# Slot tag of the gathered token rows in the overflow loop of the first expert layer (`moe_rows`)

A Trainium2 kernel in Tile, reviewed for correctness before it was run.

## The reference

~~~python
import math
import jax, jax.numpy as jnp
from jax import lax
import numpy as np
D_MODEL = 1024
BATCH = 1
SEQ = 256
DEPTH = 2
GRID_W = 64
CTX_LEN = 256
WIN_H = 8
WIN_W = 16
HD_A = 64
H_A = D_MODEL // 2 // HD_A
H_B = 4
DV_B = D_MODEL // 2 // H_B
DK_B = DV_B // 2
MLSTM_CHUNK = 64
HD_C = 128
H_C = D_MODEL // HD_C
KV_C = max(H_C // 4, 1)
Q_BLOCK = 128
ROPE_THETA = 10000.0
N_EXPERTS = 16
N_GROUPS = 4
EXP_PER_GROUP = N_EXPERTS // N_GROUPS
TOP_K = 2
D_FF_EXPERT = D_MODEL // 2
N_EVEN = (DEPTH + 1) // 2
N_ODD = DEPTH // 2
D_MIX = H_A * HD_A + H_B * DV_B
SIZES_EVEN = (H_A * HD_A, H_A * HD_A, H_A * HD_A,
              H_B * DK_B, H_B * DK_B, H_B * DV_B, H_B * DV_B, 4 * H_B)
D_IN_EVEN = sum(SIZES_EVEN)
SIZES_ODD = (H_C * HD_C, KV_C * HD_C, KV_C * HD_C)
D_IN_ODD = sum(SIZES_ODD)
EPS = 1e-6
NEG_BIG = -1e30
kernel_name = "hybrid_natten_mlstm_gqa_moe_prefix"
def rms_norm(x, g):
    xf = x.astype(jnp.float32)
    y = xf * lax.rsqrt(jnp.mean(xf * xf, axis=-1, keepdims=True) + EPS)
    return (y * g.astype(jnp.float32)).astype(x.dtype)
def modulate(x, g, shift, scale):
    return rms_norm(x, g) * (1 + scale) + shift
def split_cols(p, sizes):
    points = [int(s) for s in np.cumsum(sizes)[:-1]]
    return jnp.split(p, points, axis=-1)
def rope_2d_tables(n_tokens, head_dim):
    n_freq = head_dim // 4
    inv_freq = ROPE_THETA ** (-jnp.arange(n_freq, dtype=jnp.float32) / n_freq)
    t = jnp.arange(n_tokens)
    rows = (t // GRID_W).astype(jnp.float32)
    cols = (t % GRID_W).astype(jnp.float32)
    ang = jnp.concatenate([rows[:, None] * inv_freq, cols[:, None] * inv_freq], axis=-1)
    return jnp.cos(ang), jnp.sin(ang)
def apply_rope(x, cos, sin):
    xr = x.astype(jnp.float32).reshape(*x.shape[:-1], -1, 2)
    x0, x1 = xr[..., 0], xr[..., 1]
    c = cos[:, None, :]
    s = sin[:, None, :]
    out = jnp.stack([x0 * c - x1 * s, x0 * s + x1 * c], axis=-1).reshape(x.shape)
    return out.astype(x.dtype)
def block_attention(q, k, v):
    B, S, H, d = q.shape
    kv = k.shape[2]
    G = H // kv
    qb = q.reshape(B, S // Q_BLOCK, Q_BLOCK, kv, G, d).transpose(1, 0, 2, 3, 4, 5)
    def one_block(qi):
        s = jnp.einsum('bqkgd,btkd->bkgqt', qi, k).astype(jnp.float32)
        p = jax.nn.softmax(s, axis=-1).astype(v.dtype)
        return jnp.einsum('bkgqt,btkd->bqkgd', p, v)
    o = lax.map(one_block, qb)
    return o.transpose(1, 0, 2, 3, 4, 5).reshape(B, S, H * d)
def neighbourhood_attention(q, k, v, kc, vc, rpb):
    B, S, H, d = q.shape
    rows = S // GRID_W
    kh = min(WIN_H, rows)
    n_loc = kh * WIN_W
    qg = q.reshape(B, rows, GRID_W, H, d)
    kg = k.reshape(B, rows, GRID_W, H, d)
    vg = v.reshape(B, rows, GRID_W, H, d)
    qcol = np.arange(GRID_W)
    col_start = np.clip(qcol - WIN_W // 2, 0, GRID_W - WIN_W)
    col_idx = col_start[:, None] + np.arange(WIN_W)[None, :]
    dcol = col_idx - qcol[:, None] + (WIN_W - 1)
    def row_block(r):
        r0 = jnp.clip(r - kh // 2, 0, rows - kh)
        q_r = lax.dynamic_index_in_dim(qg, r, axis=1, keepdims=False)
        k_r = lax.dynamic_slice_in_dim(kg, r0, kh, axis=1)
        v_r = lax.dynamic_slice_in_dim(vg, r0, kh, axis=1)
        k_win = k_r[:, :, col_idx]
        v_win = v_r[:, :, col_idx]
        s_loc = jnp.einsum('bqhd,biqjhd->bhqij', q_r, k_win)
        drow = r0 + jnp.arange(kh) - r + (WIN_H - 1)
        bias = rpb[:, drow][:, :, dcol].transpose(0, 2, 1, 3)
        s_loc = s_loc + bias[None].astype(s_loc.dtype)
        s_ctx = jnp.einsum('bqhd,blhd->bhql', q_r, kc)
        s = jnp.concatenate([s_loc.reshape(B, H, GRID_W, n_loc), s_ctx], axis=-1)
        p = jax.nn.softmax(s.astype(jnp.float32), axis=-1).astype(v.dtype)
        p_loc = p[..., :n_loc].reshape(B, H, GRID_W, kh, WIN_W)
        o = jnp.einsum('bhqij,biqjhd->bqhd', p_loc, v_win) + jnp.einsum('bhql,blhd->bqhd', p[..., n_loc:], vc)
        return o
    o = lax.map(row_block, jnp.arange(rows))
    return o.transpose(1, 0, 2, 3, 4).reshape(B, S, H * d)
def mlstm_chunkwise(q, k, v, ig, lf):
    B, H, T, dk = q.shape
    dv = v.shape[-1]
    n_ch = T // MLSTM_CHUNK
    def to_chunks(a):
        return jnp.moveaxis(a.reshape(B, H, n_ch, MLSTM_CHUNK, *a.shape[3:]), 2, 0)
    causal = jnp.tril(jnp.ones((MLSTM_CHUNK, MLSTM_CHUNK), dtype=bool))
    def step(carry, inp):
        C, n, m = carry
        qj, kj, vj, ij, fj = inp
        b = jnp.cumsum(fj, axis=-1)
        a = b + m[..., None]
        Dm = jnp.where(causal, b[..., :, None] - b[..., None, :] + ij[..., None, :], NEG_BIG)
        m_row = jnp.maximum(a, Dm.max(axis=-1))
        w_intra = jnp.exp(Dm - m_row[..., None])
        w_inter = jnp.exp(a - m_row)
        qk = jnp.einsum('bhid,bhjd->bhij', qj, kj) * w_intra
        num = w_inter[..., None] * jnp.einsum('bhvd,bhid->bhiv', C, qj) + jnp.einsum('bhij,bhjv->bhiv', qk, vj)
        den = w_inter * jnp.einsum('bhd,bhid->bhi', n, qj) + qk.sum(axis=-1)
        h = num / jnp.maximum(jnp.abs(den), jnp.exp(-m_row))[..., None]
        bL = b[..., -1]
        g = bL[..., None] - b + ij
        m_new = jnp.maximum(bL + m, g.max(axis=-1))
        w_old = jnp.exp(bL + m - m_new)
        w_tok = jnp.exp(g - m_new[..., None])
        C_new = w_old[..., None, None] * C + jnp.einsum('bhj,bhjv,bhjd->bhvd', w_tok, vj, kj)
        n_new = w_old[..., None] * n + jnp.einsum('bhj,bhjd->bhd', w_tok, kj)
        return (C_new, n_new, m_new), h
    init = (jnp.zeros((B, H, dv, dk), jnp.float32), jnp.zeros((B, H, dk), jnp.float32),
            jnp.full((B, H), NEG_BIG, jnp.float32))
    _, hs = lax.scan(step, init, (to_chunks(q), to_chunks(k), to_chunks(v), to_chunks(ig), to_chunks(lf)))
    return jnp.moveaxis(hs, 0, 2).reshape(B, H, T, dv)
def even_mixer(h_lat, h_ctx, w_in, w_out, na_qg, na_kg, rpb, gate_b, ml_norm_g, need_ctx_out):
    B, S, _ = h_lat.shape
    L = h_ctx.shape[1]
    aq, ak, av, mq, mk, mv, mo, mg = split_cols(h_lat @ w_in, SIZES_EVEN)
    caq, cak, cav, cmq, cmk, cmv, cmo, cmg = split_cols(h_ctx @ w_in, SIZES_EVEN)
    def heads_a(t):
        return t.reshape(B, -1, H_A, HD_A)
    q_a = rms_norm(heads_a(aq), na_qg) * HD_A ** -0.5
    k_a = rms_norm(heads_a(ak), na_kg)
    ck_a = rms_norm(heads_a(cak), na_kg)
    cv_a = heads_a(cav)
    o_a = neighbourhood_attention(q_a, k_a, heads_a(av), ck_a, cv_a, rpb)
    def heads_b(t, dh):
        return jnp.moveaxis(t.reshape(B, -1, H_B, dh), 2, 1).astype(jnp.float32)
    q_m = jnp.concatenate([heads_b(cmq, DK_B), heads_b(mq, DK_B)], axis=2) * DK_B ** -0.5
    k_m = jnp.concatenate([heads_b(cmk, DK_B), heads_b(mk, DK_B)], axis=2)
    v_m = jnp.concatenate([heads_b(cmv, DV_B), heads_b(mv, DV_B)], axis=2)
    gates = jnp.concatenate([cmg, mg], axis=1).astype(jnp.float32) + gate_b.astype(jnp.float32)
    i_f, f_f, i_b, f_b = gates.reshape(B, L + S, 4, H_B).transpose(2, 0, 3, 1)
    def flip(t):
        return jnp.concatenate([t[:, :, :L][:, :, ::-1], t[:, :, L:][:, :, ::-1]], axis=2)
    h_f = mlstm_chunkwise(q_m, k_m, v_m, i_f, jax.nn.log_sigmoid(f_f))
    h_bw = flip(mlstm_chunkwise(flip(q_m), flip(k_m), flip(v_m), flip(i_b), flip(jax.nn.log_sigmoid(f_b))))
    h_m = jnp.moveaxis(h_f + h_bw, 1, 2)
    h_m = rms_norm(h_m, ml_norm_g.reshape(H_B, DV_B)).reshape(B, L + S, H_B * DV_B).astype(h_lat.dtype)
    h_m = h_m * jax.nn.sigmoid(jnp.concatenate([cmo, mo], axis=1))
    out_lat = jnp.concatenate([o_a, h_m[:, L:]], axis=-1) @ w_out
    if not need_ctx_out:
        return out_lat, None
    cq_a = rms_norm(heads_a(caq), na_qg) * HD_A ** -0.5
    co_a = block_attention(cq_a, ck_a, cv_a)
    out_ctx = jnp.concatenate([co_a, h_m[:, :L]], axis=-1) @ w_out
    return out_lat, out_ctx
def odd_mixer(h_lat, h_ctx, w_in, w_out, qg, kg, cos, sin, need_ctx_out):
    B, S, _ = h_lat.shape
    L = h_ctx.shape[1]
    q, k, v = split_cols(h_lat @ w_in, SIZES_ODD)
    q = apply_rope(rms_norm(q.reshape(B, S, H_C, HD_C), qg), cos, sin) * HD_C ** -0.5
    k = apply_rope(rms_norm(k.reshape(B, S, KV_C, HD_C), kg), cos, sin)
    v = v.reshape(B, S, KV_C, HD_C)
    if need_ctx_out:
        cq, ck, cv = split_cols(h_ctx @ w_in, SIZES_ODD)
    else:
        ck, cv = split_cols(h_ctx @ w_in[:, H_C * HD_C:], SIZES_ODD[1:])
    ck = rms_norm(ck.reshape(B, L, KV_C, HD_C), kg)
    cv = cv.reshape(B, L, KV_C, HD_C)
    k_all = jnp.concatenate([ck, k], axis=1)
    v_all = jnp.concatenate([cv, v], axis=1)
    out_lat = block_attention(q, k_all, v_all) @ w_out
    if not need_ctx_out:
        return out_lat, None
    cq = rms_norm(cq.reshape(B, L, H_C, HD_C), qg) * HD_C ** -0.5
    out_ctx = block_attention(cq, ck, cv) @ w_out
    return out_lat, out_ctx
def moe(h, router_w, router_b, w1, w3, w2):
    N = h.shape[0]
    scores = jax.nn.sigmoid((h @ router_w).astype(jnp.float32))
    sel = (scores + router_b.astype(jnp.float32)).reshape(N, N_GROUPS, EXP_PER_GROUP)
    group_score = lax.top_k(sel, TOP_K)[0].sum(axis=-1)
    g_idx = jnp.argmax(group_score, axis=-1)
    sel_in = jnp.take_along_axis(sel, g_idx[:, None, None], axis=1)[:, 0]
    _, local = lax.top_k(sel_in, TOP_K)
    e_idx = g_idx[:, None] * EXP_PER_GROUP + local
    w = jnp.take_along_axis(scores, e_idx, axis=-1)
    w = w / w.sum(axis=-1, keepdims=True)
    comb = (jax.nn.one_hot(e_idx, N_EXPERTS, dtype=jnp.float32) * w[..., None]).sum(axis=1).astype(h.dtype)
    y = jnp.zeros_like(h)
    for e in range(N_EXPERTS):
        y = y + comb[:, e:e + 1] * ((jax.nn.silu(h @ w1[e]) * (h @ w3[e])) @ w2[e])
    return y
def setup_inputs(seed: int = 0) -> dict:
    key = jax.random.key(seed)
    ks = jax.random.split(key, 32)
    D = D_MODEL
    def nrm(k, shape, scale):
        return jax.random.normal(k, shape, jnp.float32) * scale
    i_b = nrm(ks[13], (N_EVEN, 2, H_B), 0.1)
    f_b = 3.0 + 3.0 * jax.random.uniform(ks[14], (N_EVEN, 2, H_B), jnp.float32)
    mlstm_gate_b = jnp.stack([i_b[:, 0], f_b[:, 0], i_b[:, 1], f_b[:, 1]], axis=1).reshape(N_EVEN, 4 * H_B)
    return {
        "x": nrm(ks[0], (BATCH, SEQ, D), 1.0),
        "c": nrm(ks[1], (BATCH, D), 1.0),
        "ctx": nrm(ks[2], (BATCH, CTX_LEN, D), 1.0),
        "c_ctx": nrm(ks[3], (D,), 1.0),
        "ada_w": nrm(ks[4], (DEPTH, D, 6 * D), 0.5 * D ** -0.5),
        "ada_b": nrm(ks[5], (DEPTH, 6 * D), 0.02),
        "norm_mix_g": 1.0 + nrm(ks[6], (DEPTH, D), 0.05),
        "norm_ffn_g": 1.0 + nrm(ks[7], (DEPTH, D), 0.05),
        "even_w_in": nrm(ks[8], (N_EVEN, D, D_IN_EVEN), D ** -0.5),
        "even_w_out": nrm(ks[9], (N_EVEN, D_MIX, D), D_MIX ** -0.5),
        "na_q_norm_g": 1.0 + nrm(ks[10], (N_EVEN, HD_A), 0.05),
        "na_k_norm_g": 1.0 + nrm(ks[11], (N_EVEN, HD_A), 0.05),
        "na_rpb": nrm(ks[12], (N_EVEN, H_A, 2 * WIN_H - 1, 2 * WIN_W - 1), 0.02),
        "mlstm_gate_b": mlstm_gate_b,
        "mlstm_norm_g": 1.0 + nrm(ks[15], (N_EVEN, H_B * DV_B), 0.05),
        "odd_w_in": nrm(ks[16], (N_ODD, D, D_IN_ODD), D ** -0.5),
        "odd_w_out": nrm(ks[17], (N_ODD, H_C * HD_C, D), (H_C * HD_C) ** -0.5),
        "gqa_q_norm_g": 1.0 + nrm(ks[18], (N_ODD, HD_C), 0.05),
        "gqa_k_norm_g": 1.0 + nrm(ks[19], (N_ODD, HD_C), 0.05),
        "router_w": nrm(ks[20], (D, N_EXPERTS), D ** -0.5),
        "router_b": nrm(ks[21], (N_EXPERTS,), 0.01),
        "exp_w1": nrm(ks[22], (DEPTH, N_EXPERTS, D, D_FF_EXPERT), D ** -0.5),
        "exp_w3": nrm(ks[23], (DEPTH, N_EXPERTS, D, D_FF_EXPERT), D ** -0.5),
        "exp_w2": nrm(ks[24], (DEPTH, N_EXPERTS, D_FF_EXPERT, D), D_FF_EXPERT ** -0.5),
    }
def reference(x, c, ctx, c_ctx, ada_w, ada_b, norm_mix_g, norm_ffn_g, even_w_in, even_w_out,
              na_q_norm_g, na_k_norm_g, na_rpb, mlstm_gate_b, mlstm_norm_g, odd_w_in, odd_w_out,
              gqa_q_norm_g, gqa_k_norm_g, router_w, router_b, exp_w1, exp_w3, exp_w2):
    B, S, D = x.shape
    L = ctx.shape[1]
    cos, sin = rope_2d_tables(S, HD_C)
    silu_c = jax.nn.silu(c)
    silu_cc = jax.nn.silu(c_ctx)
    x_lat, x_ctx = x, ctx
    for l in range(DEPTH):
        last = l == DEPTH - 1
        mod_lat = (silu_c @ ada_w[l] + ada_b[l])[:, None, :]
        mod_ctx = (silu_cc @ ada_w[l] + ada_b[l])[None, None, :]
        sh1, sc1, g1, sh2, sc2, g2 = jnp.split(mod_lat, 6, axis=-1)
        csh1, csc1, cg1, csh2, csc2, cg2 = jnp.split(mod_ctx, 6, axis=-1)
        h_lat = modulate(x_lat, norm_mix_g[l], sh1, sc1)
        h_ctx = modulate(x_ctx, norm_mix_g[l], csh1, csc1)
        if l % 2 == 0:
            i = l // 2
            o_lat, o_ctx = even_mixer(h_lat, h_ctx, even_w_in[i], even_w_out[i], na_q_norm_g[i], na_k_norm_g[i],
                                      na_rpb[i], mlstm_gate_b[i], mlstm_norm_g[i], not last)
        else:
            i = l // 2
            o_lat, o_ctx = odd_mixer(h_lat, h_ctx, odd_w_in[i], odd_w_out[i], gqa_q_norm_g[i], gqa_k_norm_g[i],
                                     cos, sin, not last)
        x_lat = x_lat + g1 * o_lat
        h_lat = modulate(x_lat, norm_ffn_g[l], sh2, sc2).reshape(B * S, D)
        if last:
            y_lat = moe(h_lat, router_w, router_b, exp_w1[l], exp_w3[l], exp_w2[l])
        else:
            x_ctx = x_ctx + cg1 * o_ctx
            h_ctx = modulate(x_ctx, norm_ffn_g[l], csh2, csc2).reshape(B * L, D)
            y = moe(jnp.concatenate([h_lat, h_ctx], axis=0), router_w, router_b, exp_w1[l], exp_w3[l], exp_w2[l])
            y_lat = y[:B * S]
            x_ctx = x_ctx + cg2 * y[B * S:].reshape(B, L, D)
        x_lat = x_lat + g2 * y_lat.reshape(B, S, D)
    return x_lat
_drawn_inputs = setup_inputs
def setup_inputs(seed=0):
    import zlib
    import numpy as np
    out = dict(_drawn_inputs(seed))
    spreads = {}
    factors = {'na_q_norm_g': 8.0,
     'na_k_norm_g': 8.0,
     'na_rpb': 31.159,
     'mlstm_norm_g': 3.077,
     'gqa_q_norm_g': 8.0,
     'gqa_k_norm_g': 8.0}
    for name, (base, spread) in spreads.items():
        noise = np.random.default_rng([zlib.crc32(name.encode()), seed]).standard_normal(out[name].shape)
        drawn = base * np.exp(spread * noise) if base else spread * noise
        out[name] = __import__('jax').numpy.asarray(drawn.astype(out[name].dtype))
    for name, factor in factors.items():
        out[name] = (out[name] * factor).astype(out[name].dtype)
    return out
~~~

## The kernel before

This version deadlocked:

~~~text
DeadlockException: Deadlock detected!
Tile hi_3670 (needed by I-3672, InstTensorCopy from kernel.py::235) is waiting for a slot of tag 'hi' (without tag= or offset=, a tile's tag is its name) of pool 'ew0' (bufs=4); all of that tag's slots are held by hi_3366, hi_3370, hi_3621, hi_3625.
Tile xg_3440 (needed by I-3391, BassTileLoopBlock from kernel.py::662) is waiting for a slot of tag 'xg' (without tag= or offset=, a tile's tag is its name) of pool 'ew0' (bufs=4); all of that tag's slots are held by xg_3205, xg_3213, xg_3221, xg_3229.
If the tiles on a line above must be live at the same time, raise bufs= for their tag or give some of them another tag.
  line 1745, in kernel: with _tile.TileContext(nc) as tc:
~~~

Parts that the change does not touch are left out, as marked.

~~~python
import math
from contextlib import ExitStack
import concourse.bass as bass
import concourse.tile as tile
from concourse import mybir
F32 = mybir.dt.float32
F32R = mybir.dt.float32r
I32 = mybir.dt.int32
AF = mybir.ActivationFunctionType
OP = mybir.AluOpType
AX = mybir.AxisListType
PSUM = bass.MemoryType.PSUM
DRAM = bass.MemoryType.DRAM
P = 128
D = 1024
J = D // P
L = 256
S = 256
T = L + S
NB = T // P
H_A, HD_A = 8, 64
H_B, DK_B, DV_B = 4, 64, 128
H_C, HD_C, KV_C = 8, 128, 2
NE = 16
F = 512
EPS = 1e-6
NEG = -1e30
CAP, HALF = 128, 64
FAR = -3000.0
SMALL = (("c", (J, 2)), ("ada_b", (2, 6, J)), ("norm_mix", (2, J)), ("norm_ffn", (2, J)), ("na_q", (1,)), ("na_k", (1,)),
         ("mng", (H_B,)), ("gate_b", (1,)), ("rw", (J, 32)), ("rb", (NE,)), ("gqa", (2,)))
SMALLS = sum(math.prod(d) for _, d in SMALL)
CLR = 2
TA = 4
EARLY = [6,0,0,0,5,0,0,0]
BGA = [2]*4
BGM = [[0,1,0,1]]*4
RING3 = 4
DIRECT = 2
LOOPAT=1
# ... lines 41 to 45 left out
BGP=0
BGQ=0
PRE=2
YS=1
ADP=[0]*8
RINGX=1
PIN=1
XB=4
SQB=2
PBUF=3
YSB=2
ACB=1
AH1=0
XHB=1
RINGB=3
R2AT=1
HLB=4
OHP=0
RING4=2
XS=7
YT=11
R3AT=9
LEAD=4
PSP=()
# ... lines 70 to 75 left out
def _model(tc, nc, ctx, A, out, dbg):
    V, SC, PE, GP, SY = nc.vector, nc.scalar, nc.tensor, nc.gpsimd, nc.sync
    const = ctx.enter_context(tc.tile_pool(name="const", bufs=1, reuse_waits="tile"))
    ring = ctx.enter_context(tc.tile_pool(name="ring", bufs=RING1, reuse_waits="tile"))
    psum = ctx.enter_context(tc.tile_pool(name="psum", bufs=1, space=PSUM))
    dram = ctx.enter_context(tc.tile_pool(name="dram", bufs=1, space=DRAM))
    PB = {"a": 2, "t": 2, "o": 2, "pj": 1, "ad": 1}
    def pt_(shape, tag, dt=F32):
        return psum.tile(shape, dt, tag=tag, name=tag, bufs=PB[tag])
    def wt_(shape, tag, dt=F32):
        pool = cur["late"] if tag in cur.get("lt", ()) else cur["wk"]
        return pool.tile(shape, dt, tag=tag, name=tag, bufs=cur["wb"].get(tag, 1))
# ... lines 88 to 93 left out
    def pin(d):
        if pinned and pinned[0] is nc.cur_bb:
            tc.add_manual_dep(d.ins, pinned[1], mybir.DependencyInfo(mybir.DependencyClass.NoSync, mybir.DependencyReason.DATA), reason="order")
# ... lines 97 to 100 left out
    def wslot():
        pool = slot_pool()
        return pool.tile([P, 2048], F32, tag="w", name="w")
    def wtile(src, a, c, pool=None, t=None):
        if t is None:
            t = (pool or slot_pool()).tile([P, 2048], F32, tag="w", name="w")
# ... lines 107 to 110 left out
    xp = xst.enter_context(tc.tile_pool(name="xp", bufs=1, side="right", reuse_waits="tile"))
    XT = xp.tile([P, J, T], F32, name="XT")
    smt = const.tile([P, SMALLS], F32, name="smt")
# ... lines 114 to 125 left out
    jp = const.tile([P, P], F32, name="jp")
    GP.iota(jp, pattern=[[1, P]], base=0, channel_multiplier=-1, allow_small_or_imprecise_dtypes=True)
    slots = const.tile([P, P], F32, name="slots")
    GP.iota(slots, pattern=[[1, P]], base=0, channel_multiplier=0, allow_small_or_imprecise_dtypes=True)
    pidx = const.tile([P, 1], F32, name="pidx")
    GP.iota(pidx, pattern=[[0, 1]], base=0, channel_multiplier=1, allow_small_or_imprecise_dtypes=True)
    ident = const.tile([P, P], F32, name="ident")
    V.tensor_scalar(ident, jp, 0.0, None, op0=OP.is_equal)
    ones = const.tile([P, P], F32, name="ones")
    V.memset(ones, 1.0)
    pcol = const.tile([P, NB], F32, name="pcol")
    for b in range(NB):
        V.tensor_scalar(pcol[:, b:b + 1], pidx, float(b * P - T), None, op0=OP.add)
    home = const.tile([P, 1], F32, name="home")
    V.tensor_scalar(home, pidx, float(T), None, op0=OP.add)
    sl = const.tile([P, J, 32], F32, name="sl")
    V.memset(sl, 0.0)
    SC.activation(sl[:, :, 0:2], small["c"], AF.Silu)
    tri = const.tile([P, P], F32, name="tri")
    V.tensor_scalar(tri, jp, 0.0, None, op0=OP.is_gt)
    maskf = const.tile([P, P], F32, name="maskf")
    V.tensor_scalar(maskf, jp, 0.0, NEG, op0=OP.is_lt, op1=OP.mult)
    maskb = const.tile([P, P], F32, name="maskb")
    V.tensor_scalar(maskb, jp, 0.0, NEG, op0=OP.is_gt, op1=OP.mult)
    nothing = const.tile([P, 1], F32, name="nothing")
    hsel = const.tile([P, 32], F32, name="hsel")
# ... lines 152 to 154 left out
    def rsqrt(dst, src, mul, shape):
        x = const.tile(shape, F32, tag="nx%d" % math.prod(shape[1:]), name="nx", bufs=2)
        t = const.tile(shape, F32, tag="nt%d" % math.prod(shape[1:]), name="nt", bufs=2)
# ... lines 158 to 194 left out
    def rstd_of(quads):
        n, nb = T, NB
        tp = turned(quads, n)
        ss = const.tile([P, nb], F32, tag="ss", name="ss", bufs=2)
        V.tensor_reduce(ss, tp.rearrange("p b (q r) -> p b q r", r=32)[:, :, :, 0], axis=AX.X, op=OP.add)
        r = const.tile([P, nb], F32, tag="rs", name="rs", bufs=2)
# ... lines 201 to 204 left out
    mod = [const.tile([P, 6, J, 2], F32, name=f"mod{l}") for l in range(2)]
# ... lines 206 to 222 left out
    def affine(l, sh, which):
        a = const.tile([P, J, 2], F32, name=f"A{l}{which}")
# ... lines 225 to 242 left out
    def moe_shift(l, lat0, pool, tag, B2):
        nm = 2 - lat0
        brow = pool.tile([P, nm, D], F32, name=f"brow{l}")
        lgb = pool.tile([P, nm, NE], F32, name=f"lgb{l}")
# ... lines 247 to 262 left out
    def moe_front(l, lat0, A2, pool):
# ... lines 264 to 266 left out
        u = pool.tile([P, J, n], F32, name=f"u{l}")
        stat = pt_([P, n], "a")
        fold = pool.tile([P, 64], F32, name=f"fold{l}")
# ... lines 270 to 290 left out
        SQ = {}
        def finish(rt, put_row, brow, lgb, counts=None):
# ... lines 293 to 297 left out
            rs = rt.tile([P, nb], F32, name="rs")
# ... lines 299 to 306 left out
            R = lambda name, k=NE: rt.tile([P, nb, k], F32, name=name)
# ... lines 308 to 320 left out
            def ranks(dst, src, x, name):
                d = rt.tile([P, x, 4, 4], F32, name="d" + name)
# ... lines 323 to 351 left out
    FIX = 2
    DYN = NE - FIX
    NX = 16
# ... lines 355 to 367 left out
    def blocks_beyond(rt, cn, cap, step, n, y, ctl):
        R = lambda name, *k: rt.tile([P, *k], F32, name=name)
# ... lines 370 to 394 left out
    below = const.tile([P, 4, 4], F32, name="below")
    V.tensor_tensor(below, slots[:, None, 0:4].to_broadcast([P, 4, 4]), slots[:, 0:4, None].to_broadcast([P, 4, 4]), op=OP.is_lt)
    V.tensor_scalar(below, below, -1.2e-38, None, op0=OP.mult)
    BIG = 6
    BLOCKS = [(0,), (1,), (8, 9), (2,), (3,), (10, 11), (4,), (5,), (12, 13), (6,), (7,), (14, 15)]
# ... lines 400 to 406 left out
                self.todo += (up(i) if i < len(BLOCKS) else []) + (down(i - 1) if i > FIX else [])
        def load(self):
            l, x, q = self.todo.pop(0)
            w = self.w[x]
            if l < FIX:
                src = w[l]
            else:
                if l not in self.reg:
                    c = NX + 1 + l
                    self.reg[l] = nc.values_load(self.ctl[0:1, c:c + 1], engines=[mybir.EngineType.SP], min_val=0, max_val=NE - 1)
                src = w[bass.ds(self.reg[l], 1)].rearrange("o p j f -> p (o j) f")
            m = 4 if x < 2 else 2
            self.loaded[l, x, q] = wtile(src[:, m * q:m * q + m, :], m, 2048 // m)
        def take(self, *key):
            while key not in self.loaded:
                self.load()
            return self.loaded[key]
    def moe_rows(finish, shift, rows, yacc, fst, st, rt, ahead1, stream):
        yr = None
        n, nb = T, NB
        w1, w3, w2 = experts(0)
        halves = {}
        def put_row(b, i, tp, r, shift):
            if i == 0:
                halves[b] = wt_([P, D], "xg")
            half = halves_of(halves[b], i)
            if i:
                V.scalar_tensor_tensor(half, tp, r, shift, op0=OP.mult, op1=OP.add)
                SY.dma_start(rows[b * P:(b + 1) * P, :], halves[b])
            else:
                SC.activation(half, tp, AF.Copy, scale=r)
                GP.tensor_tensor(half, half, shift, op=OP.add)
        cn = pt_([P, NE], "pj")
        def counts(msk):
            for b in range(nb):
                PE.matmul(cn, lhsT=ones, rhs=msk[:, b, :], start=(b == 0), stop=(b == nb - 1))
        pos, wts, msk = finish(rt, put_row, *shift, counts)
        bg(99)
        fst.close()
        cur["late"] = st.enter_context(tc.tile_pool(name="late0", bufs=1, side="right", reuse_waits="tile"))
        if RINGX:
            ringx = st.enter_context(tc.tile_pool(name="ringx", bufs=RINGX, side="right", reuse_waits="tile"))
            rings[:0] = [ringx] * RINGX
            for _ in range(RINGX):
                stream.load()
        aux = rt.tile([P, nb, NE, 4], F32R, name="aux")
        lpos, lwts = rt.tile([P, nb, NE], F32, name="lpos"), rt.tile([P, nb, NE], F32, name="lwts")
        GP.memset(aux[:, :, :, 3].bitcast(F32), 0.0)
        def put_aux(aux, pos, wts):
            m = pos.shape[-1]
            SC.copy(aux[:, :, :, 1], wts)
            V.tensor_tensor(aux[:, :, :, 2], wts, aux[:, :, :, 1].bitcast(F32), op=OP.subtract)
            V.tensor_tensor(aux[:, :, :, 0], pcol[:, :, None].to_broadcast([P, nb, m]), pos, op=OP.subtract)
        put_aux(aux[:, :, 0:FIX], pos[:, :, 0:FIX], wts[:, :, 0:FIX])
        IDX, IDX2, WE, XG, XH, XL, H13, AC, AH, AL, BACK, Y = ({} for _ in range(12))
        is_small = lambda i: len(BLOCKS[i]) == 2
        def parts():
            for i in range(len(BLOCKS) + 1):
                if i < len(BLOCKS):
                    if is_small(i):
                        yield None
                    else:
                        for x in range(2):
                            for q in range(4):
                                w = stream.take(BLOCKS[i][0], x, q // 2)
                                yield splitw(w[:, 2 * (q % 2):2 * (q % 2) + 2, :], GP if i == 0 and x == 0 and q < PRE else V)
                if i:
                    if is_small(i - 1):
                        yield None
                    else:
                        for q in range(4):
                            yield splitw(stream.take(BLOCKS[i - 1][0], 2, q // 2)[:, q % 2, :])
        ahead, source = [], parts()
        def part():
            while len(ahead) <= LOOK and None not in ahead:
                ahead.append(next(source, None))
            return ahead.pop(0)
        def one_hot(i):
            ls = BLOCKS[i]
            m = len(ls)
            src = (pos if i < FIX else lpos)[:, :, ls[0]:ls[0] + m, None]
            oh = wt_([P, nb, P], "oh", F32R)
            V.tensor_tensor(oh.rearrange("p b (l r) -> p b l r", l=m), slots[:, None, None, 0:P // m].to_broadcast([P, nb, m, P // m]),
                            src.to_broadcast([P, nb, m, P // m]), op=OP.is_equal)
            return oh
        def slot_rows(oh, auxcol, idx, we, m=1):
            tb = pt_([P, 4 * m], "ad")
            for b in range(nb):
                PE.matmul(tb, lhsT=oh[:, b], rhs=auxcol(b), start=(b == 0), stop=(b == nb - 1))
            for i in range(m):
                s = slice(P // m * i, P // m * (i + 1))
                V.tensor_scalar(idx[s], tb[s, 4 * i:4 * i + 1], home[s], None, op0=OP.add)
                V.tensor_reduce(we[s], tb[s, 4 * i + 1:4 * i + 3], axis=AX.X, op=OP.add)
            return tb
        def way_back(ohs, back):
            bp = pt_([P, T], "pj")
            for b in range(nb):
                PE.transpose(bp[:, b * P:(b + 1) * P], ohs[:, b].bitcast(F32), ident)
            SC.copy(back, bp)
        def gather(idx):
            xg = wt_([P, D], "xg")
            GP.indirect_dma_start(out=xg, out_offset=None, in_=rows[:, :],
                                  in_offset=bass.IndirectOffsetOnAxis(ap=idx[:, :1], axis=0))
            return xg
        def scatter(ys, idx):
            GP.indirect_dma_start(out=yacc[:, :], out_offset=bass.IndirectOffsetOnAxis(ap=idx[:, :1], axis=0),
                                  in_=ys, in_offset=None, compute_op=OP.add)
        def table(i):
            l, m = BLOCKS[i][0], len(BLOCKS[i])
            IDX[i], WE[i] = wt_([P, 1], "idx", I32), wt_([P, 1], "we")
            oh = one_hot(i)
            tb = slot_rows(oh, lambda b: aux[:, b, l:l + m, :], IDX[i], WE[i], m)
            if m == 2:
                IDX2[i] = wt_([HALF, 1], "idx2", I32)
                V.tensor_tensor(IDX2[i], tb[HALF:, 4:5], home[HALF:], op=OP.add)
            if i:
                XG[i] = gather(IDX[i])
            return oh
        def x_split(i, h, xt):
            s = slice(4 * h, 4 * h + 4)
            if is_small(i):
                (V.tensor_copy if h else SC.copy)(XH[i][:, s], xt)
                return None
            SC.copy(XH[i][:, s], xt)
            return V.tensor_tensor(XL[i][:, s], xt, XH[i][:, s].bitcast(F32), op=OP.subtract)
        def x_turn(i):
            if is_small(i):
                XH[i] = wt_([P, J, P], "xh")
            else:
                XH[i], XL[i] = wt_([P, J, P], "xh", F32R), wt_([P, J, P], "xl", F32R)
            for h in range(2):
                xt = pt_([P, 4, P], "a")
                for j in range(4):
                    PE.transpose(xt[:, j, :], XG[i][:, (4 * h + j) * P:(4 * h + j + 1) * P], ident)
                x_split(i, h, xt)
        def x_first(oh):
            XH[0], XL[0] = wt_([P, J, P], "xh", F32R), wt_([P, J, P], "xl", F32R)
            for h in range(2):
                xt = pt_([P, 4, P], "a")
                for j in range(4):
                    for b in range(nb):
                        PE.matmul(xt[:, j, :], lhsT=halves[b][:, (4 * h + j) * P:(4 * h + j + 1) * P], rhs=oh[:, b].bitcast(F32),
                                  start=(b == 0), stop=(b == nb - 1))
                if h == 0:
                    SC.activation(nothing, xt[:, 0, 0:1], AF.Silu)
                done = x_split(0, h, xt)
            return done
        def two_halves(out, lhsT, rhs, start, stop):
            with_last = PE.matmul(out[HALF:], lhsT=lhsT[:, HALF:], rhs=rhs[1], start=start, stop=stop)
            with tc.issue_after(with_last.ins):
                PE.matmul(out[0:HALF], lhsT=lhsT[:, 0:HALF], rhs=rhs[0], start=start, stop=stop)
        def up(i):
            H13[i] = []
            for x in range(2):
                h_ = pt_([P, F], "o")
                H13[i].append(h_)
                if is_small(i):
                    if x == 0:
                        assert part() is None
                    for q in range(2):
                        ws = [stream.take(l, x, q) for l in BLOCKS[i]]
                        for k in range(4):
                            two_halves(h_, XH[i][:, 4 * q + k, :], [w[:, k, :] for w in ws], q + k == 0, 4 * q + k == J - 1)
                    continue
                for kk in range(4):
                    hi, lo = part()
                    for k in (2 * kk, 2 * kk + 1):
                        PE.matmul(h_, lhsT=XH[i][:, k, :], rhs=hi[:, k % 2, :], start=(k == 0), stop=False)
                        PE.matmul(h_, lhsT=XH[i][:, k, :], rhs=lo[:, k % 2, :], start=False, stop=False)
                        PE.matmul(h_, lhsT=XL[i][:, k, :], rhs=hi[:, k % 2, :], start=False, stop=(k == J - 1))
        def silu_product(ac, h1, h3):
            chunks = lambda t: t.rearrange("p (q k) -> p k q", k=4)
            a = ac.rearrange("p (k q) -> p k q", k=4)
            SC.activation(a, chunks(h1), AF.Silu)
            V.tensor_tensor(a, a, chunks(h3), op=OP.mult)
        def gated(i):
            AC[i] = wt_([P, F], "ac")
            silu_product(AC[i], *H13[i])
        def a_turn(i):
            at = pt_([P, 4, P], "pj")
            for k in range(4):
                PE.transpose(at[:, k, :], AC[i][:, k * P:(k + 1) * P], ident)
            if is_small(i):
                AH[i] = wt_([P, 4, P], "ah")
                SC.copy(AH[i], at)
                return
            AH[i], AL[i] = wt_([P, 4, P], "ah", F32R), wt_([P, 4, P], "al", F32R)
            SC.copy(AH[i], at)
            V.tensor_tensor(AL[i], at, AH[i].bitcast(F32), op=OP.subtract)
        DIR = range(len(BLOCKS) - DIRECT, len(BLOCKS))
        def down_(i):
            yp = [pt_([P, 512], "t") for _ in range(2)]
            if is_small(i):
                assert part() is None
            for k in range(4):
                if is_small(i):
                    ws = [stream.take(l, 2, k // 2)[:, k % 2, :] for l in BLOCKS[i]]
                else:
                    hi, lo = part()
                for c in range(2):
                    s = slice(c * 512, (c + 1) * 512)
                    if is_small(i):
                        two_halves(yp[c], AH[i][:, k, :], [w[:, s] for w in ws], k == 0, k == 3)
                        continue
                    PE.matmul(yp[c], lhsT=AH[i][:, k, :], rhs=hi[:, s], start=(k == 0), stop=False)
                    PE.matmul(yp[c], lhsT=AH[i][:, k, :], rhs=lo[:, s], start=False, stop=False)
                    PE.matmul(yp[c], lhsT=AL[i][:, k, :], rhs=hi[:, s], start=False, stop=(k == 3))
                yield
            if i in DIR:
                Y[i] = wt_([P, D], "ys" if i < DIR[-1] else "xh", F32R), wt_([P, D], "xg", F32R)
                for c in range(2):
                    yh, yl = (y[:, c * 512:(c + 1) * 512] for y in Y[i])
                    SC.activation(yh, yp[c], AF.Copy, scale=WE[i])
                    V.scalar_tensor_tensor(yl, yp[c], WE[i], yh.bitcast(F32), op0=OP.mult, op1=OP.subtract)
            elif is_small(i):
                ys = [wt_([P, D], "ys")[0:HALF] for _ in range(2)]
                for c in range(2):
                    s = slice(c * 512, (c + 1) * 512)
                    SC.activation(ys[0][:, s], yp[c][0:HALF], AF.Copy, scale=WE[i][0:HALF])
                    V.tensor_tensor(ys[1][:, s], yp[c][HALF:], WE[i][HALF:, 0:1].to_broadcast([HALF, 512]), op=OP.mult)
                scatter(ys[0], IDX[i][0:HALF])
                scatter(ys[1], IDX2[i])
            else:
                ys = wt_([P, D], "ys")
                for c in range(2):
                    SC.activation(ys[:, c * 512:(c + 1) * 512], yp[c], AF.Copy, scale=WE[i])
                scatter(ys, IDX[i])
            yield
        def residual0(j, ps):
            for m in range(2):
                s = slice(m * L, (m + 1) * L)
                V.scalar_tensor_tensor(XT[:, j, s], ps[:, s], mod[0][:, 5, j, m:m + 1], XT[:, j, s], op0=OP.mult, op1=OP.add)
        oh0 = table(0)
        nx = NX
        ctl = rt.tile([1, nx + 1 + NE], I32, name="ctl")
        stream.ctl = ctl
        space = wt_([P, F], "ac")
        rank, perm = ranked(cn, space, ((FIX, 0, DYN),), ctl)
        cap = rt.tile([P, NE], F32, name="cap")
        V.memset(cap, float(CAP))
        V.tensor_scalar(cap[:, FIX:], rank, BIG - 0.5, float(CAP - HALF), op0=OP.is_lt, op1=OP.mult)
        V.tensor_scalar(cap[:, FIX:], cap[:, FIX:], float(HALF), None, op0=OP.add)
        y = wt_([P, T], "y")
        lst = blocks_beyond(rt, cn, cap, CAP, n, y, ctl)
        for dst, src in ((lpos, pos), (lwts, wts)):
            for b in range(0, nb, 2):
                t = y[:, 0:2 * DYN * DYN].rearrange("p (b r e) -> p b r e", b=2, r=DYN)
                for i in range(2):
                    V.tensor_tensor(t[:, i], perm, src[:, b + i, None, FIX:].to_broadcast([P, DYN, DYN]), op=OP.mult)
                V.tensor_reduce(dst[:, b:b + 2, FIX:], t, axis=AX.X, op=OP.add)
        for _ in range(PRE):
            ahead.append(next(source))
        todo = nc.values_load(ctl[0:1, nx:nx + 1], min_val=0, max_val=nx)
        est = ExitStack()
        fb = est.enter_context(tc.tile_pool(name="fb0", bufs=1, reuse_waits="tile"))
        with tc.For_i(0, todo, 1) as it:
            e = nc.values_load(ctl[0:1, bass.ds(it, 1)], min_val=0, max_val=NE - 1)
            off = fb.tile([P, 1], F32, name="off")
            V.tensor_copy(off, lst[:, 2, bass.ds(it, 1)])
            px = fb.tile([P, nb], F32, name="px")
            V.tensor_copy(px, pos[:, :, bass.ds(e, 1)].rearrange("p b o -> p (b o)"))
            V.tensor_scalar(px, px, off, None, op0=OP.subtract)
            wx = fb.tile([P, nb], F32, name="wx0")
            V.tensor_copy(wx, wts[:, :, bass.ds(e, 1)].rearrange("p b o -> p (b o)"))
            axx = fb.tile([P, nb, 1, 4], F32R, name="axx")
            V.memset(axx.bitcast(F32), 0.0)
            put_aux(axx, px[:, :, None], wx[:, :, None])
            idx, we = fb.tile([P, 1], I32, name="idxf"), fb.tile([P, 1], F32, name="wef")
            ohs = wt_([P, nb, P], "oh", F32R)
            V.tensor_tensor(ohs, slots[:, None, :].to_broadcast([P, nb, P]), px[:, :, None].to_broadcast([P, nb, P]), op=OP.is_equal)
            slot_rows(ohs, lambda b: axx[:, b, 0, :], idx, we)
            xg = gather(idx)
            back = wt_([P, T], "y")
            way_back(ohs, back)
            xs = wt_([P, J, P], "xh")
            for i in range(2):
                xt = pt_([P, 4, P], "a")
                for j in range(4):
                    PE.transpose(xt[:, j, :], xg[:, (4 * i + j) * P:(4 * i + j + 1) * P], ident)
                V.tensor_copy(xs[:, 4 * i:4 * i + 4], xt)
            hh = []
            for wsrc in (w1, w3):
                src = wsrc[bass.ds(e, 1)].rearrange("o p j f -> p (o j) f")
                h_ = pt_([P, F], "o")
                hh.append(h_)
                for kk in range(4):
                    w = wt_([P, 1024], ("xl", "ys")[kk % 2]).rearrange("p (a b) -> p a b", a=2)
                    SY.dma_start(w, src[:, 2 * kk:2 * kk + 2, :])
                    for i in range(2):
                        k = 2 * kk + i
                        PE.matmul(h_, lhsT=xs[:, k, :], rhs=w[:, i, :], start=(k == 0), stop=(k == J - 1))
            ac = wt_([P, F], "ac")
            silu_product(ac, *hh)
            at = pt_([P, 4, P], "pj")
            for k in range(4):
                PE.transpose(at[:, k, :], ac[:, k * P:(k + 1) * P], ident)
            as_ = wt_([P, 4, P], "ah")
            V.tensor_copy(as_, at)
            src = w2[bass.ds(e, 1)].rearrange("o p j d -> p (o j) d")
            yp = [pt_([P, 512], "t") for _ in range(2)]
            for k in range(4):
                w = wt_([P, D], ("xl", "ys")[k % 2])
                SY.dma_start(w, src[:, k, :])
                for c in range(2):
                    PE.matmul(yp[c], lhsT=as_[:, k, :], rhs=w[:, c * 512:(c + 1) * 512],
                              start=(k == 0), stop=(k == 3))
            ys = wt_([P, D], "ys")
            SC.activation(ys[:, 0:512], yp[0], AF.Copy, scale=we)
            V.tensor_scalar(ys[:, 512:], yp[1], we, None, op0=OP.mult)
            for j in range(J):
                o = pt_([P, T], "a")
                PE.matmul(o, lhsT=ys[:, j * P:(j + 1) * P], rhs=back, start=True, stop=True)
                residual0(j, o)
        est.close()
        turned0 = x_first(oh0)
        table(1)
        with tc.issue_after(turned0.ins):
            put_aux(aux[:, :, FIX:], lpos[:, :, FIX:], lwts[:, :, FIX:])
            for _ in range(PRE, LOOK + 1):
                ahead.append(next(source))
            for i in range(2, LEAD):
                table(i)
        n_ = len(BLOCKS)
        for i in range(n_ + 1):
            if i < n_:
                up(i)
            if i + 1 < n_:
                x_turn(i + 1)
            if i == n_ - 1:
                backs = wt_([P, 2, T], "xg", F32R)
                for d in DIR:
                    BACK[d] = backs[:, DIR[-1] - d, :]
                    way_back(one_hot(d), BACK[d])
            if i == n_:
                while stream.todo:
                    stream.load()
                ahead1(AH1)
                yr = [wslot().rearrange("p (a c) -> p a c", a=2) for _ in range(2)]
                for b in range(2):
                    pin(SY.dma_start(yr[b], yacc[b * 2 * P:(b + 1) * 2 * P, :].rearrange("(a p) c -> p a c", p=P)))
                ahead1(6)
            dn = down_(i - 1) if i else iter(())
            next(dn, None)
            if i < n_:
                gated(i)
            next(dn, None)
            next(dn, None)
            if i < n_:
                a_turn(i)
            next(dn, None)
            next(dn, None)
            if i + LEAD < n_:
                table(i + LEAD)
        acc = {}
        def put_back(j, es, first, last):
            for e in es:
                for y in Y[e]:
                    PE.matmul(acc[j], lhsT=y[:, j * P:(j + 1) * P], rhs=BACK[e], start=first, stop=last and y is Y[e][1],
                              skip_group_check=True)
                    first = False
        def sums(j):
            for b in range(nb):
                PE.matmul(acc[j][:, b * P:(b + 1) * P], lhsT=yr[b // 2][:, b % 2, j * P:(j + 1) * P], rhs=ident,
                          start=False, stop=b == nb - 1, skip_group_check=True)
        quads, held = pt_([P, T], "ad"), {}
        tags = ("a", "a", "o", "o", "pj", "t", "t", "a")
        for j0, j1 in ((0, 6), (6, 8)):
            for j in range(j0, j1):
                acc[j] = pt_([P, T], tags[j])
                put_back(j, DIR[:-1], True, False)
            for j in range(j0, j1):
# ... lines 778 to 783 left out
    def moe_chip(finish, shift, fst, rt, rowp):
        n, nb = S, S // P
        w1, w3, w2 = experts(1)
        r_hi = rowp.tile([P, nb, D], F32R, name="r_hi")
        r_lo = rowp.tile([P, nb, D], F32R, name="r_lo")
# ... lines 789 to 800 left out
        fb = fst.enter_context(tc.tile_pool(name="fb1", bufs=1, reuse_waits="tile"))
        if RING4:
            ring4 = fst.enter_context(tc.tile_pool(name="ring4", bufs=RING4, reuse_waits="tile"))
# ... lines 804 to 807 left out
        QUART = HALF // 2
        MED = 5
        LAST = FIX + 1 + MED
        SMALL0 = LAST + 1
        LANES = SMALL0 + DYN - 1 - MED
        GROUPS = [(0, 1), (9, 10), (2, 3), (11, 12), (4, 5), (13, 14), (6, 7), (15, 16), (LAST,)]
        OH, X = {}, {}
# ... lines 815 to 940 left out
        R = lambda name, *k: rt.tile([P, *k], F32, name=name)
        nx = NX
        ctl = rt.tile([1, nx + 1 + LANES], I32, name="ctl")
        RANKS = ((FIX, 0, 1), (FIX + 2, 1, MED), (SMALL0, MED + 1, DYN - 1 - MED))
# ... lines 945 to 1005 left out
        def further():
            todo = nc.values_load(ctl[0:1, nx:nx + 1], min_val=0, max_val=nx)
            with tc.For_i(0, todo, 1) as it:
                e = nc.values_load(ctl[0:1, bass.ds(it, 1)], min_val=0, max_val=NE - 1)
                off = fb.tile([P, 1], F32, name="off")
                V.tensor_copy(off, lst[:, 2, bass.ds(it, 1)])
                px = fb.tile([P, nb, 1], F32, name="px")
                V.tensor_copy(px, pos[:, :, bass.ds(e, 1)])
                V.tensor_scalar(px, px, off, None, op0=OP.subtract)
                wx = fb.tile([P, nb, 1], F32, name="wx")
                V.tensor_copy(wx, wts[:, :, bass.ds(e, 1)])
                oh = fb.tile([P, nb, HALF], F32R, name="ohf")
# ... lines 1018 to 1027 left out
                we = fb.tile([P, 1], F32, name="wef")
# ... lines 1029 to 1047 left out
        AHEAD = [(2, 2), (1, 1), (1, 1), (0, 0), (2, 2)] + [(0, 0)] * 4
# ... lines 1049 to 1100 left out
    zp = m0.enter_context(tc.tile_pool(name="zp", bufs=1, reuse_waits="tile"))
    qz = [zp.tile([P, 2, T], F32, tag="qz", name="qz", bufs=5) for _ in range(4)]
    oa_hi, oa_lo = {}, {}
    mqz = [zp.tile([P, T], F32, tag="mqz", name="mqz", bufs=H_B) for _ in range(H_B)]
    mo = [zp.tile([P, T], F32, tag="mo", name="mo", bufs=H_B) for _ in range(H_B)]
    wk = m0.enter_context(tc.tile_pool(name="wk", bufs=2, reuse_waits="tile"))
# ... lines 1107 to 1110 left out
    qsel = const.tile([P, 2], F32, name="qsel")
    V.tensor_scalar(qsel, hsel[:, 0:2], small["na_q"], HD_A ** -0.5, op0=OP.mult, op1=OP.mult)
    msel = const.tile([P, 2], F32, name="msel")
# ... lines 1114 to 1117 left out
    mp = mst.enter_context(tc.tile_pool(name="mp", bufs=1, reuse_waits="tile"))
    mk = mp.tile([P, 2, T], F32, name="mk")
    mv = mp.tile([P, NB, H_B, DV_B + 1], F32, name="mv")
    cols = mp.tile([P, 3, NB, 64], F32, name="cols")
    hst = ExitStack()
    hp = hst.enter_context(tc.tile_pool(name="hp", bufs=1, reuse_waits="tile"))
    h_hi = [hp.tile([P, T], F32R, name=f"h_hi{j}") for j in range(J)]
    h_lo = [hp.tile([P, T], F32R, name=f"h_lo{j}") for j in range(J)]
# ... lines 1126 to 1142 left out
    ap = at.enter_context(tc.tile_pool(name="att", bufs=1, reuse_waits="tile"))
    gz = ap.tile([P, T], F32, name="gz")
    ga = ap.tile([P, 3, T], F32, name="ga")
    ka = ap.tile([P, 4, T], F32, name="ka")
    va = ap.tile([P, NB, 512], F32, name="va")
# ... lines 1148 to 1184 left out
    rq = ap.tile([P, NB, H_A], F32, name="rq")
    rk = ap.tile([P, NB, H_A], F32, name="rk")
# ... lines 1187 to 1218 left out
    def attention(pr):
        nb_ = ap.tile([P, 2, 6, 64], F32, tag="nab", name="nab", bufs=2)
        SY.dma_start(nb_, A["nabias"][:, 2 * pr:2 * pr + 2])
        for lat in range(2):
            nk = 4 if lat else 2
            pT = [ap.tile([P, 4, 256], F32, tag="pT", name="pT", bufs=2) for _ in range(2)]
# ... lines 1225 to 1252 left out
            if not lat:
                both = zp.tile([P, 2, T], F32R, tag="qz", name="oa", bufs=5)
# ... lines 1255 to 1264 left out
    def gates():
# ... lines 1266 to 1280 left out
        HB = slice(64, 128)
# ... lines 1282 to 1333 left out
    rows = dram.tile([T + P, D], F32, name="rows")
    yacc = dram.tile([T + P, D], F32, name="yacc")
# ... lines 1336 to 1359 left out
    REACH = ({0: [(128, 512)], 1: [(256, 512)], 2: [(384, 512)], 3: []},
             {0: [(256, 512)], 1: [(0, 128), (256, 512)], 2: [], 3: [(256, 384)]})
    SPAN = ({0: [(0, 512)], 1: [(128, 512)], 2: [(256, 512)], 3: [(384, 512)]},
            {0: [(0, 128), (256, 512)], 1: [(0, 512)], 2: [(256, 384)], 3: [(256, 512)]})
    KEYS = ([[0], [0, 1], [0, 1, 2], [0, 1, 2, 3]], [[0, 1], [1], [0, 1, 2, 3], [0, 1, 3]])
    om_hi, om_lo = {}, {}
    xp = ctx.enter_context(tc.tile_pool(name="xp2", bufs=1, side="right", reuse_waits="tile"))
    XT = xp.tile([P, J, T], F32, name="XT2")
    SY.dma_start(XT, xsrc)
    mw = mst.enter_context(tc.tile_pool(name="mw", bufs=1, reuse_waits="tile"))
    wgts = {}
    def mlstm_front(h):
        pr = h // 2
        wgt = wgts[h] = {}
        for d in range(2):
# ... lines 1375 to 1381 left out
            for c in range(NB):
                w = mw.tile([P, T], F32, tag="w", name="w", bufs=16)
# ... lines 1384 to 1395 left out
    def mlstm_tail(h):
        wgt = wgts.pop(h)
        hs = mw.tile([P, NB, DV_B], F32, tag="hs", name="hs", bufs=2)
# ... lines 1399 to 1430 left out
        om_hi[h] = zp.tile([P, T], F32R, tag="mqz", name="om_hi", bufs=H_B)
        om_lo[h] = zp.tile([P, T], F32R, tag="mo", name="om_lo", bufs=H_B)
# ... lines 1433 to 1471 left out
    rings[R2AT:R2AT] = [more.enter_context(tc.tile_pool(name="ring2", bufs=RING2, side="right", reuse_waits="tile"))] * RING2
    fst = ExitStack()
    frp = fst.enter_context(tc.tile_pool(name="fr0", bufs=1, side="right", reuse_waits="tile"))
# ... lines 1475 to 1489 left out
    rt = st.enter_context(tc.tile_pool(name="rt0", bufs=1, reuse_waits="tile"))
    wk = st.enter_context(tc.tile_pool(name="ew0", bufs=2, reuse_waits="tile"))
    cur.update(wk=wk, wb={"y": 1, "xg": 4, "xh": XHB, "xl": XHB, "ys": YSB, "hi": HLB, "lo": HLB, "oh": 2, "ah": 2, "al": 2, "ac": ACB, "idx": 6, "idx2": 6, "we": 6},
               lt=("ys", "ah", "al", "ac", "oh", "idx", "idx2", "we"))
    w_in1 = A["odd_w_in"][0].rearrange("(j p) c -> p j c", p=P)
    first_w = {}
# ... lines 1496 to 1502 left out
    ring2 = ctx.enter_context(tc.tile_pool(name="ring2b", bufs=RINGB, side="right", reuse_waits="tile"))
    rings.extend([ring2] * RINGB)
    m1 = ExitStack()
    wk = m1.enter_context(tc.tile_pool(name="wk1", bufs=2, reuse_waits="tile"))
    cur.update(wk=wk, lt=(), wb={"hi": 2, "lo": 2, "x": XB, "y": 2, "sq": SQB, "p": PBUF, "mx": 4, "sm": 4, "pT": 2})
    c1 = m1.enter_context(tc.tile_pool(name="c1", bufs=1, reuse_waits="tile"))
    hst = ExitStack()
    hp = hst.enter_context(tc.tile_pool(name="h1p", bufs=1, side="right", reuse_waits="tile"))
    cs = c1.tile([P, 2, S], F32, name="cs")
    SC.dma_start(cs, A["rope"])
    rot = c1.tile([P, P], F32, name="rot")
    SC.dma_start(rot, A["rot"])
    qg = c1.tile([P, 2], F32, name="qg1")
# ... lines 1516 to 1518 left out
    h_hi = [hp.tile([P, T], F32R, name=f"g_hi{j}") for j in range(J)]
    h_lo = [hp.tile([P, T], F32R, name=f"g_lo{j}") for j in range(J)]
# ... lines 1521 to 1530 left out
    q1 = [c1.tile([P, S], F32, tag="q1", name="q1", bufs=H_C) for _ in range(H_C)]
    k1 = c1.tile([P, KV_C, T], F32, name="k1")
    v1 = c1.tile([P, NB, KV_C * HD_C], F32, name="v1")
    o_hi = {}
    o_lo = c1.tile([P, H_C, S], F32R, name="o_lo")
    rq1 = c1.tile([P, H_C, 2], F32, name="rq1")
    rk1 = c1.tile([P, KV_C, NB], F32, name="rk1")
# ... lines 1538 to 1598 left out
    def attend(h):
# ... lines 1600 to 1619 left out
        o_hi[h] = c1.tile([P, S], F32R, tag="q1", name="o_hi", bufs=H_C)
# ... lines 1621 to 1656 left out
    ring3 = ctx.enter_context(tc.tile_pool(name="ring3", bufs=RING3, side="right", reuse_waits="tile"))
# ... lines 1658 to 1667 left out
    frp = fst.enter_context(tc.tile_pool(name="fr1", bufs=1, side="right", reuse_waits="tile"))
# ... lines 1669 to 1677 left out
    rt = st.enter_context(tc.tile_pool(name="rt1", bufs=1, reuse_waits="tile"))
    wk = st.enter_context(tc.tile_pool(name="ew1", bufs=1, reuse_waits="tile"))
    pslot = wk.tile([P, 5], F32, name="pslot")
# ... lines 1681 to 1686 left out
    posT = wk.tile([P, S], F32R, name="posT")
# ... lines 1688 to 1694 left out
def layout(inputs):
# ... lines 1696 to 1706 left out
    r["smalls"] = np.ascontiguousarray(np.concatenate([
        np.stack([rows(a["c_ctx"]), rows(a["c"][0])], axis=2).reshape(P, -1),
        rows(a["ada_b"]), rows(a["norm_mix_g"]), rows(a["norm_ffn_g"]),
        np.tile(a["na_q_norm_g"][0], 2)[:, None], np.tile(a["na_k_norm_g"][0], 2)[:, None],
# ... lines 1711 to 1732 left out
def kernel(**inputs):
# ... lines 1734 to 1740 left out
    for name, a in layout(inputs).items():
        arrays[f"in_{name}_dram"] = a
        args[name] = nc.dram_tensor(f"in_{name}_dram", a.shape, _mybir.dt.from_np(a.dtype), kind="ExternalInput").ap()
    out = nc.dram_tensor("out_0_dram", (D, S), F32, kind="ExternalOutput").ap()
# ... lines 1745 to 1749 left out
~~~

## The change

The overflow loop of the first expert layer gathers up to 128 token rows per trip for experts whose tokens exceed their fixed block. The four `xg` slots are occupied by the normalised rows in `halves`, which stay live past the loop because `x_first` multiplies them with the one-hot matrix of block 0. `gather` therefore takes a tag argument, and the loop places its rows in the `hi` tag. That tag has four slots of the same size, and only the first `PRE` weight splits are in use at that point.

~~~diff
--- before.py
+++ after.py
@@ -502,10 +502,10 @@
             bp = pt_([P, T], "pj")
             for b in range(nb):
                 PE.transpose(bp[:, b * P:(b + 1) * P], ohs[:, b].bitcast(F32), ident)
             SC.copy(back, bp)
-        def gather(idx):
-            xg = wt_([P, D], "xg")
+        def gather(idx, tag="xg"):
+            xg = wt_([P, D], tag)
             GP.indirect_dma_start(out=xg, out_offset=None, in_=rows[:, :],
                                   in_offset=bass.IndirectOffsetOnAxis(ap=idx[:, :1], axis=0))
             return xg
         def scatter(ys, idx):
@@ -674,9 +674,9 @@
             idx, we = fb.tile([P, 1], I32, name="idxf"), fb.tile([P, 1], F32, name="wef")
             ohs = wt_([P, nb, P], "oh", F32R)
             V.tensor_tensor(ohs, slots[:, None, :].to_broadcast([P, nb, P]), px[:, :, None].to_broadcast([P, nb, P]), op=OP.is_equal)
             slot_rows(ohs, lambda b: axx[:, b, 0, :], idx, we)
-            xg = gather(idx)
+            xg = gather(idx, "hi")
             back = wt_([P, T], "y")
             way_back(ohs, back)
             xs = wt_([P, J, P], "xh")
             for i in range(2):
~~~

## The check

The check is the build for the chip, then a run in the instruction-level simulator with its race detector on. The run must end, and the outputs must be finite and agree with the reference within bounds. The ways it can end:

A. it passes
B. a data race: two accesses to the same memory (SBUF, PSUM or DRAM) that nothing orders, a PSUM bank conflict among them
C. a semaphore race: a wait that different increments can meet, or an increment or clear that is not ordered with a wait and can change what the wait sees
D. deadlock or hang: instructions wait on each other for ever, whether the build finds the cycle, the simulator stops, or the run times out
E. NaN or inf turns up in an output or on the way
F. wrong values: finite, but they differ from the reference by more than the check allows
G. a read of memory that was never written or still holds another tile's data, or an access out of bounds
H. the build refuses the kernel: no space, an operand or instruction that the hardware rules do not allow, or a check of the builder such as low-precision accumulation
I. the chip stops the program with an error

## The review, before the run

**The old cycle.** `halves[b] = wt_([P, D], "xg")` fills all four `xg` slots. They are freed only by the matmuls in `x_first(oh0)`, which is traced after the loop. `x_first` needs tags `a`, `xh` and `xl`, whose next tiles in code order belong to the loop. The loop in turn needed a fifth `xg`. Nothing inside the loop takes `xg` any more, so this edge is gone.

**Least trusted place: `hi` across the loop.** `HLB=4`. Before the loop, `for _ in range(PRE): ahead.append(next(source))` takes two slots, which live until `up(0)`. The loop takes a third and frees it after its eight transposes.

The old report shows hi_3621 and hi_3625 holding slots while the loop was still waiting, so later work can be hoisted above the loop. If they could still go first, all four slots would be held until `up(0)`, and `up(0)` needs `x_first`, which follows the loop. That would be a new deadlock.

First writes within one tag follow code order, however. The loop's tile now precedes those two, so they must wait for it. The old report supports this across loop blocks. `x_first` had its inputs ready and would have freed `xg`, yet it was not hoisted, which fits its `a`, `xh` and `xl` tiles queuing behind the loop's.

**Other tags the loop needs after `xg`.** The old report stopped at `xg`, so these deserve a count.
- `oh`: two slots, with only `oh0` live.
- `y`: one slot. The earlier `y` is last read by the `lpos`/`lwts` reductions. `lst` cannot live in it, because `y` is overwritten while `lst` is still needed.
- `ac`: one slot. `space` serves `ranked`, and `perm` is last read before the loop.
- `xh`, `xl`: one slot each, untouched before the loop. The weight tiles in `xl` rotate inside it.
- `ys`, `ah`: two slots each, none held.
- PSUM: `cn` on `pj` is finished after `blocks_beyond`, and the table's `ad` tile is already read. `a`, `o` and `t` need at most two each.

**After the loop.**
- `hi`: two tiles from `PRE` plus hi_3621 and hi_3625 make four. hi_3670 follows the first `up(0)` matmuls, which free one.
- `xg`: `x_first` frees four and tables 1 to 3 take three. Each `x_turn(i + 1)` frees one before `table(i + LEAD)` takes one. At the end `backs` and two `Y` halves make three.
- `idx`, `we`: at most five blocks live against six slots.
- `issue_after(turned0.ins)` only orders later Vector work behind `x_first`, which needs none of it.

**Shape and dtype.** The gathered tile is `[P, D]` F32, 4096 bytes per partition. A `hi` tile holds 2×512 or 1024 four-byte elements, so the slot does not grow. Mixed F32 and F32R under one tag is already done for `xh`, `xl` and `ys`. The transposes read the tile as F32 against `ident`.

**Races and reuse.** The loop writes `hi` by indirect DMA and PE transposes read it; both are tracked accesses on a pool tile. Trips are separated by the back-edge barrier. The later `splitw` writer waits for the slot's release. `rows` is a tracked DRAM tile, written by the `SY.dma_start` in `put_row` before any gather.

**Uninitialised reads.** The indirect DMA writes all 128 rows. Empty slots point to `home`, row T+p, inside `rows` of T+P rows, as for the other gathers. If `todo` is zero, nothing in the loop runs.

**Numerics.** The data and arithmetic are unchanged; only the address moves. `x_first` selects rows exactly in fp32. Its four chains per bank run one after another, so a later `start` clears bits of finished sums only.

**Residual risk.** The earlier build stopped while scheduling, so scheduling beyond that point was not shown to work.

Chances: A 80%, B 2%, C 1%, D 9%, E 1%, F 3%, G 1%, H 3%, I 0%.

Forecast: A

## The result

The version gave wrong values.

~~~text
output 0 (1, 256, 1024): relative error 1.645e-01 (under 2e-2 is asked for); farthest at (0, 169, 287): -0.1594919115304947 for -2.761575698852539
~~~

## The repair

A later version passed the same check. Against the failing version:

~~~diff
--- before.py
+++ after.py
@@ -716,18 +716,20 @@
             for j in range(J):
                 o = pt_([P, T], "a")
                 PE.matmul(o, lhsT=ys[:, j * P:(j + 1) * P], rhs=back, start=True, stop=True)
                 residual0(j, o)
         est.close()
         turned0 = x_first(oh0)
         table(1)
         with tc.issue_after(turned0.ins):
             put_aux(aux[:, :, FIX:], lpos[:, :, FIX:], lwts[:, :, FIX:])
+            second = aux[:, :, FIX + BIG:, 0].rearrange("p b (i l) -> p b i l", l=2)[:, :, :, 1]
+            V.tensor_scalar(second, second.bitcast(F32), float(-HALF), None, op0=OP.add)
             for _ in range(PRE, LOOK + 1):
                 ahead.append(next(source))
             for i in range(2, LEAD):
                 table(i)
         n_ = len(BLOCKS)
         for i in range(n_ + 1):
             if i < n_:
                 up(i)
             if i + 1 < n_:
~~~

## Why

**The fault.** The row numbers in the filled slots of the second expert in every two-expert block come out 64 too large. The faulty lines stood in the kernel before the change; that version deadlocked while it was built, so they had not been executed there.

`pcol` holds token − T, so `put_aux` stores token − T − pos in column 0 of `aux`. `slot_rows` multiplies this by the one-hot matrix and adds `home`, which is T plus the partition number:

`V.tensor_scalar(idx[s], tb[s, 4 * i:4 * i + 1], home[s], None, op0=OP.add)`

The sum is token + partition − pos. It equals the token only if the slot's partition equals pos. That holds for a block of one expert, where `one_hot` compares pos with `slots` 0 to 127.

A block of two experts compares each with `slots[:, None, None, 0:P // m]`, that is 0 to 63, and lays the two results side by side. The second expert's slot for pos r is therefore partition 64 + r, and `home` counts the extra 64.

Take token 100 with pos 5 in lane 9. `aux` holds 100 − 512 − 5 = −417. The slot is partition 69 and `home` is 581, so the index is 164.

`IDX2` makes the same sum from `tb[HALF:, 4:5]` and `home[HALF:]`.

**What follows from it.** For token t, lanes 9, 11, 13 and 15 gather row t + 64 of `rows`: another token's normalised row or, for t from 448, a row past the last token. For lanes 9, 11 and 13, `scatter(ys[1], IDX2[i])` adds the result to row t + 64 of `yacc` as well, so token t loses its share and another row receives a foreign one.

Lane 15 belongs to a `DIR` block. It goes back through a one-hot matrix, hence to the right token, but with an output computed from the wrong row. The combine weights are right, since columns 1 and 2 of `aux` contain no position.

Filled slots reach at most row 511 + 64 = 575, inside the T + P = 640 rows, so nothing goes out of bounds. The values stay finite, and the only message is the relative error of 1.645e-01.

**The repair.** `aux[:, :, FIX + BIG:, 0]` starts at lane 8. Viewed as pairs, index 1 picks lanes 9, 11, 13 and 15. The `tensor_scalar` adds −64 to them, so the example becomes −481 + 581 = 100.

Empty slots still read 0 + `home`, and the one-hot matrices of these blocks are built from `lpos`, which stays as it was. The repair sits before `table(2)`, the first table of a two-expert block. Since gather and scatter indices both come from this column, it cures the cause. It is the only difference between the failing and the passing version.

**What has nothing to do with it.** The `hi` tag in the overflow loop stays in the version that passed. The failing version was built and ran to its end, so the old deadlock was gone. The overflow loop uses all 128 slots with pos less `off`, so its index sum is right. `issue_after(turned0.ins)` only orders the instructions.

**Not settled.** The size 0.1645 and the place (0, 169, 287) were not derived. They depend on how many tokens lanes 9, 11, 13 and 15 carried and on everything after the first expert layer.

## On a chip

It would do the same harm on a chip: the index arithmetic is legal and in bounds, so wrong rows would be gathered and accumulated with no error raised. This rests on the code alone; no chip run is shown.

## The review in hindsight

The step that went wrong is "The data and arithmetic are unchanged; only the address moves." The sentence is true of the change, but the review took the unchanged arithmetic to be right. The version before had deadlocked while it was built, so no run had confirmed any of its numbers.

The review did mark that build as stopping early, but drew from it only that "scheduling beyond that point was not shown to work". Values were not shown to work either, yet F received 3%.

The second gap is in the index check: "Empty slots point to `home`, row T+p". Only the empty slot was worked out. A filled slot in the upper half of a two-expert block was not.

The code shows it in three lines: `one_hot` uses `slots[:, None, None, 0:P // m]`, `put_aux` stores `pcol` minus pos, and `slot_rows` adds `home[s]` for s from 64. With pos 0 in the second half, the sum is the token plus 64.

The conclusion about the slots held up. The move to `hi` did clear the cycle, and the build got through scheduling.

## What to carry to other kernels

When a kernel that deadlocked in the build is unblocked, no run of that version has yet checked its arithmetic; check all of it, not just the lines of the change. Where two groups share the 128 partitions, put numbers into an index formula for a filled slot of the second half: a position counted from 0 within the group and a partition number differ by the half's start. Working out only empty slots, or only blocks with one group, does not show this offset.
